# A change to a kernel

A Trainium2 kernel in Tile for eight cores. Each change is traced through the code before it is run; then its result is given, and at the end why.

## The inputs

From the reference program:

~~~python
D_MODEL = 2048
BATCH = 1
SEQ = 256
DEPTH = 1
PLE_DIM = 256
ATTN_HEADS = 8
ATTN_HEAD_DIM = 128
ATTN_BLOCK = 128
MLSTM_HEADS = 4
MLSTM_QK_DIM = 128
MLSTM_V_DIM = 256
MLSTM_CHUNK = 64
CONV_WIDTH = 4
ATTN_WIDTH = ATTN_HEADS * ATTN_HEAD_DIM
MLSTM_QK_WIDTH = MLSTM_HEADS * MLSTM_QK_DIM
MLSTM_WIDTH = MLSTM_HEADS * MLSTM_V_DIM
MIX_WIDTH = ATTN_WIDTH + MLSTM_WIDTH
D_FF = -(-8 * D_MODEL // (3 * 256)) * 256
IN_WIDTHS = (ATTN_WIDTH, ATTN_WIDTH, ATTN_WIDTH, ATTN_HEADS,
             MLSTM_QK_WIDTH, MLSTM_QK_WIDTH, MLSTM_WIDTH, MLSTM_HEADS, MLSTM_HEADS, MLSTM_WIDTH)
IN_COLS = sum(IN_WIDTHS)
EPS = 1e-6
kernel_name = 'fox_mlstm_parallel_hybrid_block'
_first_inputs = setup_float32
_narrow_inputs = setup_float32
~~~

The reference program's inputs, by name, type and shape, before any split over the cores:

~~~text
x: bfloat16 [1, 256, 2048]
p: bfloat16 [1, 1, 256, 256]
w_norm_mix: bfloat16 [1, 2048]
w_in: bfloat16 [1, 2048, 6160]
fox_f_bias: bfloat16 [1, 8]
q_norm_w: bfloat16 [1, 128]
k_norm_w: bfloat16 [1, 128]
mlstm_conv_w: bfloat16 [1, 4, 1024]
mlstm_conv_b: bfloat16 [1, 1024]
mlstm_i_bias: bfloat16 [1, 4]
mlstm_f_bias: bfloat16 [1, 4]
mlstm_out_norm_w: bfloat16 [1, 1024]
w_out: bfloat16 [1, 2048, 2048]
w_norm_ffn: bfloat16 [1, 2048]
w_ffn_gate: bfloat16 [1, 2048, 5632]
w_ffn_up: bfloat16 [1, 2048, 5632]
w_ffn_down: bfloat16 [1, 5632, 2048]
w_norm_ple: bfloat16 [1, 2048]
w_ple_gate: bfloat16 [1, 2048, 2048]
w_ple_proj: bfloat16 [1, 256, 2048]
w_ple_post_norm: bfloat16 [1, 2048]
~~~

## The kernel

This version passes the check below.

~~~python
import concourse.bass as bass
from concourse import mybir
from concourse.replica_groups import get_cc_xor_peer_info, get_hbm_peer
BF = mybir.dt.bfloat16
F32 = mybir.dt.float32
ALU = mybir.AluOpType
ACTF = mybir.ActivationFunctionType
AX = mybir.AxisListType
GROUPS = [list(range(8))]
EPS = 1e-6
QS = 128 ** -0.5
BIG = 1e30
D = 2048
NFF = 704
def input_shard_spec():
    c = ("core_a", "core_b", "hbm")
    q = ("hbm", "core_a", "core_b")
    pair = ("core_a", "core_b")
    return {
        "x": (None, None, "hbm"),
        "w_norm_mix": (None, "hbm"),
        "w_in": (None, "hbm", None),
        "fox_f_bias": (None, c),
        "mlstm_i_bias": (None, pair),
        "mlstm_f_bias": (None, pair),
        "mlstm_out_norm_w": (None, c),
        "w_out": (None, None, q),
        "w_norm_ffn": (None, q),
        "w_ffn_gate": (None, None, c),
        "w_ffn_up": (None, None, c),
        "w_ffn_down": (None, c, None),
        "w_norm_ple": (None, q),
        "w_ple_gate": (None, None, q),
        "w_ple_proj": (None, None, q),
        "w_ple_post_norm": (None, q),
    }
class InOrder:
    def __init__(self, tc, eng):
        self.tc, self.eng, self.last, self.on = tc, eng, None, True
    def __getattr__(self, name):
        fn = getattr(self.eng, name)
        def call(*a, **k):
            one = fn(*a, **k)
            ins = getattr(one, "ins", None)
            if ins is not None:
                if self.on and self.last is not None:
                    self.tc.add_manual_dep(ins, self.last, mybir.DependencyInfo(mybir.DependencyClass.NoSync,
                                                                                mybir.DependencyReason.DATA))
                self.last = ins.name
            return one
        return call
def kernel(tc, ins, outs):
    nc = tc.nc
    out = outs[0][0]
    V, A, PE, GP, SP = nc.vector, nc.scalar, nc.tensor, nc.gpsimd, nc.sync
    with tc.sbuf_pool(name="sb", bufs=1) as sb, tc.sbuf_pool(name="wk", bufs=2) as wk, tc.sbuf_pool(name="ov", bufs=1) as ov, \
            tc.psum_pool(name="ps", bufs=5) as ps, tc.psum_pool(name="pq", bufs=1) as pq, tc.psum_pool(name="pt", bufs=2) as pt:
        def T(name, shape, dt=F32):
            return sb.tile(shape, dt, name=name)
        def O(name, kb, shape, dt=F32):
            return ov.tile(shape, dt, name=name, offset=int(kb * 1024))
        def P(name, shape=(128, 512), dt=F32):
            return ps.tile(list(shape), dt, name=name, tag="acc")
        def PQ(name, shape=(128, 512), dt=F32):
            return pq.tile(list(shape), dt, name=name, tag="own")
        def PT(name, shape, dt=BF):
            return pt.tile(list(shape), dt, name=name, tag="tp")
        mm = PE.matmul
        tsl = [slice(0, 128), slice(128, 256)]
        rvg = T("rvg", [128, 8])
        rvq = [T(f"rvq{t}", [128, 2, 1, 128]) for t in range(2)]
        rvm = [T(f"rvm{t}", [128, 2, 128]) for t in range(2)]
        rvv = [T(f"rvv{t}", [128, 3, 128]) for t in range(2)]
        rvo = [T(f"rvo{t}", [128, 1, 128]) for t in range(2)]
        m1 = [T(f"m1{h}", [128, 256], BF) for h in range(2)]
        e1 = [T(f"e1{h}", [128, 8, 256], BF) for h in range(2)]
        m2 = [T(f"m2{h}", [128, 258 + 4 * h], BF) for h in range(2)]
        e2 = [T(f"e2{h}", [128, 8, 258 + 4 * h], BF) for h in range(2)]
        m3 = [T(f"m3{h}", [128, 8, 256], BF) for h in range(2)]
        e3 = [e1[h][:, :, 0:256] for h in range(2)]
        m4 = [T(f"m4{h}", [128, 258 + 2 * h], BF) for h in range(2)]
        m5 = [T(f"m5{h}", [128, 256], BF) for h in range(2)]
        shared = [rvg[:]] + [r[:] for r in rvq + rvm + rvv + rvo + e1 + e2]
        with tc.collective(replica_groups=GROUPS, shared_outs=shared, sems=21) as cc:
            body(tc, ins, out, T, O, P, PQ, PT, wk, cc, rvg, rvq, rvm, rvv, rvo, m1, e1, m2, e2, m3, e3, m4, m5)
def body(tc, ins, out, T, O, P, PQ, PT, wk, cc, rvg, rvq, rvm, rvv, rvo, m1, e1, m2, e2, m3, e3, m4, m5):
    nc = tc.nc
    GP, SP = nc.gpsimd, nc.sync
    V, A, PE = (InOrder(tc, e) for e in (nc.vector, nc.scalar, nc.tensor))
    mm = PE.matmul
    tsl = [slice(0, 128), slice(128, 256)]
    def swap(i, dst, src, ns=1500):
        for arm in tc.SwitchCoreId([mybir.EngineType.Pool]):
            pr = get_hbm_peer(arm.pa)
            cc.remote_dma(dst, src, remote_sem=cc.sems[i], pid=pr.peer_pid, routing_id=pr.peer_routing_id,
                          dma_engine_mask=pr.peer_dma_mask)
        cc.wait_inc(cc.sems[i], 16, acquire=[dst], expected_ns=ns)
    hist = []
    NOSYNC = mybir.DependencyInfo(mybir.DependencyClass.NoSync, mybir.DependencyReason.DATA)
    SYNC = mybir.DependencyInfo(mybir.DependencyClass.Sync, mybir.DependencyReason.DATA)
    def bulk(dst, src, after=None, depth=4):
        one = SP.dma_start(out=dst, in_=src)
        if hist:
            tc.add_manual_dep(one.ins, hist[-1], NOSYNC)
        if len(hist) >= depth:
            tc.add_manual_dep(one.ins, hist[-depth], SYNC)
        if after is not None:
            tc.add_manual_dep(one.ins, after, SYNC)
        hist.append(one.ins.name)
    xsrc = ins["x"][0].rearrange("(t p) d -> p t d", p=128)
    x = O("x", 24, [128, 2, 1024], BF)
    prm = T("prm", [8, 128], BF)
    bias = T("bias", [128, 3], BF)
    prm2 = T("prm2", [12, 128], BF)
    SP.dma_start(out=x[:, 0, :], in_=xsrc[:, 0, :])
    nc.scalar.dma_start(out=prm[:], in_=ins["w_norm_mix"][0].rearrange("(k p) -> k p", p=128))
    nc.scalar.dma_start(out=x[:, 1, :], in_=xsrc[:, 1, :])
    pid = SP.partition_id()
    j2 = pid // 2
    pidA = nc.scalar.partition_id()
    bA, oA = (pidA + 1) % 2, pidA % 2
    pidV = nc.vector.partition_id()
    jV = pidV // 2
    nc.scalar.preload_act_table_set("natural_log_exp_and_others")
    wsrc = ins["w_in"][0].rearrange("(k p) c -> p k c", p=128)
    wb = {}
    woff = {"aq": 0, "ak": 4, "mq": 8, "mk": 10, "mv": 12, "av": 16, "mo": 20}
    wg = T("wg", [128, 8, 16], BF)
    def load_in(nm, off, n, parts, **how):
        wb[nm] = O("w_" + nm, woff[nm], [128, 8, n], BF)
        m = 8 // parts
        for i in range(parts):
            bulk(wb[nm][:, i * m:(i + 1) * m, :], wsrc[:, i * m:(i + 1) * m, bass.ds(off, n)], **how)
    load_in("aq", j2 * 256, 256, 2)
    for i, goff in enumerate((3072, 5128)):
        SP.dma_start(out=wg[:, :, 8 * i:8 * i + 8], in_=wsrc[:, :, goff:goff + 8])
    load_in("ak", j2 * 256 + 1024, 256, 2)
    load_in("mq", j2 * 128 + 3080, 128, 2)
    load_in("mk", j2 * 128 + 3592, 128, 2)
    load_in("mv", j2 * 256 + 4104, 256, 2)
    load_in("av", j2 * 256 + 2048, 256, 2, depth=2)
    pin = T("pin", [128, 2, 256], BF)
    wpp = T("wpp", [128, 2, 256], BF)
    wo = T("wo", [128, 16, 256], BF)
    wosrc = ins["w_out"][0].rearrange("(k p) c -> p k c", p=128)
    rows = T("rows", [128, 3, 256], BF)
    gsrc = ins["w_ffn_gate"][0].rearrange("(k p) c -> p k c", p=128)
    usrc = ins["w_ffn_up"][0].rearrange("(k p) c -> p k c", p=128)
    wgu = []
    for c0, n in ((0, 384), (384, 320)):
        wgu.append(T(f"wgu{len(wgu)}", [128, 16, 2, n], BF))
    def load_gu(i, k):
        c0, n = ((0, 384), (384, 320))[i]
        bulk(wgu[i][:, k:k + 2, 0, :], gsrc[:, k:k + 2, c0:c0 + n])
        bulk(wgu[i][:, k:k + 2, 1, :], usrc[:, k:k + 2, c0:c0 + n])
    def load_row(i, nm):
        bulk(rows[:, i, :], ins[nm][0:1, :].partition_broadcast(128))
    ident = T("ident", [128, 128])
    with tc.high_priority():
        GP.memset(ident[:], 1.0)
        GP.affine_select(ident[:], ident[:], pattern=[[-1, 128]], compare_op=ALU.is_equal, fill=0.0, base=0,
                         channel_multiplier=1)
    identb = T("identb", [128, 128], BF)
    V.tensor_copy(identb[:], ident[:])
    ones = T("ones", [128, 128])
    V.memset(ones[:], 1.0)
    onesb = T("onesb", [128, 128], BF)
    V.memset(onesb[:], 1.0 / 128)
    onecb = T("onecb", [128, 1], BF)
    V.memset(onecb[:], 1.0)
    zrow = T("zrow", [128, 128])
    V.memset(zrow[:], 0.0)
    epsc = T("epsc", [128, 1])
    V.memset(epsc[:], EPS)
    nhalf = T("nhalf", [128, 8])
    V.memset(nhalf[:], -0.5)
    pidG = GP.partition_id()
    hdG = (pidG // 2) * 128
    for s_ in range(2):
        GP.dma_start(out=prm2[2 + 4 * s_:6 + 4 * s_, :], in_=ins["mlstm_conv_w"][0][:, bass.ds(hdG + 512 * s_, 128)])
        GP.dma_start(out=prm2[10 + s_:11 + s_, :], in_=ins["mlstm_conv_b"][0:1, bass.ds(hdG + 512 * s_, 128)])
    GP.dma_start(out=prm2[0:1, :], in_=ins["q_norm_w"][0:1, :])
    GP.dma_start(out=prm2[1:2, :], in_=ins["k_norm_w"][0:1, :])
    maskp = T("maskp", [128, 128])
    GP.memset(maskp[:], 0.0)
    GP.affine_select(maskp[:], maskp[:], pattern=[[1, 128]], compare_op=ALU.is_ge, fill=BIG, base=0,
                     channel_multiplier=-1)
    maskb = T("maskb", [128, 128], BF)
    GP.memset(maskb[:], 0.0)
    GP.affine_select(maskb[:], maskb[:], pattern=[[-1, 128]], compare_op=ALU.is_ge, fill=-BIG, base=0,
                     channel_multiplier=1)
    up = T("up", [128, 2, 259], BF)
    GP.memset(up[:], 0.0)
    GP.dma_start(out=bias[:, 0:1], in_=ins["fox_f_bias"][0:1, 0:1].partition_broadcast(128))
    GP.dma_start(out=bias[:, 1:2], in_=ins["mlstm_f_bias"][0:1, 0:1].partition_broadcast(128))
    GP.dma_start(out=bias[:, 2:3], in_=ins["mlstm_i_bias"][0:1, 0:1].partition_broadcast(128))
    uext = T("uext", [128, 256])
    nuext = T("nuext", [128, 256])
    GP.memset(uext[:], 1.0)
    GP.affine_select(uext[:, 0:128], uext[:, 0:128], pattern=[[1, 128]], compare_op=ALU.is_ge, fill=0.0, base=0,
                     channel_multiplier=-1)
    onw = T("onw", [128, 128], BF)
    GP.dma_start(out=onw[:], in_=ins["mlstm_out_norm_w"][0:1, :].partition_broadcast(128))
    wu = P("wu")
    for i in range(8):
        mm(wu[:, 0:128], identb[:], identb[:], start=True, stop=True)
    prp = PT("prp", [128, 33])
    PE.transpose(prp[:, 0:8], prm[0:8, :], identb[0:8, 0:8])
    wcol = T("wcol", [128, 8])
    V.tensor_copy(wcol[:], prp[:, 0:8])
    ssx = T("ssx", [128, 2])
    V.scalar_tensor_tensor(m3[0][:, 0:4, :].rearrange("p a b -> p (a b)"), x[:, 0, :], 1.0, x[:, 0, :], ALU.mult, ALU.mult, accum_out=ssx[:, 0:1])
    xhi = O("xhi", 28, [128, 8, 256], BF)
    xlo = O("xlo", 32, [128, 8, 256], BF)
    xt = []
    for i in range(2):
        tp = PT("xt", [128, 4, 256])
        for t in range(2):
            for k in range(4):
                kk = 4 * i + k
                PE.transpose(tp[:, k, tsl[t]], x[:, t, kk * 128:(kk + 1) * 128], identb[:])
        xt.append(tp)
        for k in range(4):
            kk = 4 * i + k
            if i == 0:
                A.activation(xhi[:, kk, :], tp[:, k, :], ACTF.Copy, scale=wcol[:, kk:kk + 1])
            else:
                V.tensor_scalar(xhi[:, kk, :], tp[:, k, :], wcol[:, kk:kk + 1], None, op0=ALU.mult)
    for i in range(2):
        tp = xt[i]
        for k in range(4):
            kk = 4 * i + k
            V.scalar_tensor_tensor(xlo[:, kk, :], tp[:, k, :], wcol[:, kk:kk + 1], xhi[:, kk, :], ALU.mult,
                                   ALU.subtract)
    A.activation(m3[1][:, 0:4, :].rearrange("p a b -> p (a b)"), x[:, 1, :], ACTF.Square, accum_out=ssx[:, 1:2])
    V.tensor_scalar(nuext[:], uext[:], -1.0, None, op0=ALU.mult)
    sg = T("sg", [128, 2, 4])
    go = T("go", [128, 2, 1])
    def proj_gates():
        gp = P("gp")
        for xx in (xhi, xlo):
            if xx is xlo:
                yield
            for t in range(2):
                for k in range(8):
                    mm(gp[:, 16 * t:16 * t + 16], xx[:, k, tsl[t]], wg[:, k, :], start=(t == 0 and xx is xhi and k == 0),
                       stop=(t == 1 and xx is xlo and k == 7))
        gpv = gp[:, 0:32].rearrange("p (t c) -> p t c", t=2)
        V.tensor_copy(sg[:, :, 0:1], gpv[:, :, bass.ds(jV * 2 + (pidV + 1) % 2, 1)])
        V.tensor_copy(sg[:, :, 1:2], gpv[:, :, bass.ds(jV + 12, 1)])
        V.tensor_copy(sg[:, :, 2:3], gpv[:, :, bass.ds(jV + 8, 1)])
        V.tensor_copy(sg[:, :, 3:4], ssx[:].rearrange("p (t c) -> p t c", c=1))
        swap(0, rvg[:], sg[:].rearrange("p t c -> p (t c)"))
        V.tensor_copy(go[:], gpv[:, :, bass.ds(pidV, 1)])
    psq, psm, psv, pso = {}, {}, {}, {}
    def proj_qk(t, i):
        nm = ("aq", "ak")[i]
        if i == 0:
            psq[t] = (P, PQ)[t]("p_qk", [128, 2, 2, 128])
        p_ = psq[t]
        for xx in (xhi, xlo):
            for h in range(2):
                for k in range(8):
                    mm(p_[:, i, h, :], wb[nm][:, k, h * 128:(h + 1) * 128], xx[:, k, tsl[t]],
                       start=(i == 0 and h == 0 and xx is xhi and k == 0), stop=(i == 1 and h == 1 and xx is xlo and k == 7))
                if i == 1 and h == 1 and xx is xlo:
                    s_ = wk.tile([128, 2, 1, 128], F32, name="sq_")
                    A.copy(s_[:], p_[:, :, bass.ds(bA, 1), :])
                    swap(1 + 4 * t, rvq[t][:], s_[:])
                    o_ = psq[t] = wk.tile([128, 2, 1, 128], F32, name="oq_")
                    A.copy(o_[:], p_[:, :, bass.ds(oA, 1), :])
                yield
    def proj_mqk(t):
        p_ = P("p_mqk", [128, 2, 128])
        for i, nm in enumerate(("mq", "mk")):
            for k in range(8):
                mm(p_[:, i, :], wb[nm][:, k, :], xhi[:, k, tsl[t]], start=(k == 0), stop=(k == 7))
            if i == 1:
                s_ = psm[t] = wk.tile([128, 2, 128], F32, name="sm_")
                A.copy(s_[:], p_[:])
                swap(2 + 4 * t, rvm[t][:], s_[:])
            yield
    def proj_v(t):
        p_ = P("p_v", [128, 2, 2, 128])
        for i, nm in enumerate(("mv", "av")):
            for k in range(8):
                mm(p_[:, i, :, :].rearrange("p h c -> p (h c)"), xhi[:, k, tsl[t]], wb[nm][:, k, :], start=(k == 0), stop=(k == 7))
                if k == 3:
                    yield
            if i == 1:
                b_ = psv[t] = wk.tile([128, 2, 2, 1, 128], F32, name="vb_")
                A.copy(b_[:, 0], p_[:, :, bass.ds(bA, 1), :])
                A.copy(b_[:, 1], p_[:, :, bass.ds(oA, 1), :])
                swap(3 + 4 * t, rvv[t][:], b_[:].rearrange("p a b o c -> p (a b o) c")[:, 0:3, :])
            yield
    def proj_o(t):
        p_ = pso[t] = P("p_o", [128, 2, 128])
        for k in range(8):
            mm(p_[:].rearrange("p h c -> p (h c)"), xhi[:, k, tsl[t]], wb["mo"][:, k, :], start=(k == 0), stop=(k == 7))
            if k == 3:
                yield
        s_ = wk.tile([128, 1, 128], F32, name="so_")
        A.copy(s_[:], p_[:, bass.ds(bA, 1), :])
        swap(4 + 4 * t, rvo[t][:], s_[:], None)
        o_ = pso[t] = wk.tile([128, 1, 128], F32, name="oo_")
        A.copy(o_[:], p_[:, bass.ds(oA, 1), :])
        yield
    pc = T("pc", [128, 12])
    wqs = T("wqs", [128, 1])
    hcb = T("hcb", [128, 2])
    dg = T("dg", [128, 8, 128], BF)
    def params():
        prp2 = PT("prp2", [128, 33])
        PE.transpose(prp2[:, 0:12], prm2[:], identb[0:12, 0:12])
        A.copy(pc[:], prp2[:, 0:12])
        V.tensor_scalar(wqs[:], pc[:, 0:1], QS, None, op0=ALU.mult)
        V.tensor_scalar(hcb[:], pc[:, 10:12], -1.0, None, op0=ALU.mult)
        for j in range(8):
            A.activation(dg[:, j, :], identb[:], ACTF.Copy, scale=pc[:, 2 + j:3 + j])
    msx = T("msx", [128, 2])
    emsx = T("emsx", [128, 2])
    rstd = T("rstd", [128, 2])
    nrstd = T("nrstd", [128, 2])
    gt = T("gt", [128, 2, 3])
    lf = T("lf", [128, 2, 2])
    dgr = T("dgr", [128, 2, 128])
    dge = T("dge", [128, 2, 128])
    tmp = {}
    def gates():
        rv = rvg[:].rearrange("p (t c) -> p t c", t=2)
        V.tensor_tensor(msx[:].rearrange("p (t c) -> p t c", c=1), ssx[:].rearrange("p (t c) -> p t c", c=1), rv[:, :, 3:4], ALU.add)
        V.tensor_scalar(msx[:], msx[:], 1.0 / D, EPS, op0=ALU.mult, op1=ALU.add)
        lnx = T("lnx", [128, 2])
        A.activation(lnx[:], msx[:], ACTF.Ln)
        A.activation(rstd[:], lnx[:], ACTF.Exp, scale=-0.5)
        gs_ = tmp["gsum"] = T("gsum", [128, 2, 3])
        V.tensor_tensor(gs_[:, :, 0:1], go[:], rv[:, :, 0:1], ALU.add)
        V.tensor_tensor(gs_[:, :, 1:3], sg[:, :, 1:3], rv[:, :, 1:3], ALU.add)
        V.tensor_scalar(emsx[:], msx[:], EPS, None, op0=ALU.mult)
    def gates2():
        gs_ = tmp["gsum"]
        for t in range(2):
            V.scalar_tensor_tensor(gt[:, t, :], gs_[:, t, :], rstd[:, t:t + 1], bias[:], ALU.mult, ALU.add)
        V.tensor_scalar(nrstd[:], rstd[:], -1.0, None, op0=ALU.mult)
        gab = T("gab", [128, 2, 2])
        A.activation(gab[:], gt[:, :, 0:2], ACTF.Abs)
        gex = T("gex", [128, 2, 2])
        A.activation(gex[:], gab[:], ACTF.Exp, scale=-1.0)
        gln = T("gln", [128, 2, 2])
        A.activation(gln[:], gex[:], ACTF.Ln, bias=1.0)
        for t in range(2):
            V.tensor_scalar(dgr[:, t, :], ident[:], rstd[:, t:t + 1], None, op0=ALU.mult)
            V.tensor_scalar(dge[:, t, :], ident[:], emsx[:, t:t + 1], None, op0=ALU.mult)
        V.scalar_tensor_tensor(lf[:], gt[:, :, 0:2], 0.0, gln[:], ALU.min, ALU.subtract)
    def bc(ap):
        return ap.to_broadcast([128, 128])
    rrow = T("rrow", [128, 256])
    acol = T("acol", [128, 2])
    mrow = T("mrow", [128, 256])
    enm = T("enm", [128, 256])
    enc = T("enc", [128, 2])
    wt = [T("wt0", [128, 1, 128]), T("wt1", [128, 2, 128])]
    def rowscale():
        rrp = P("rrp")
        for t in range(2):
            mm(rrp[:, tsl[t]], ones[:], dgr[:, t, :], start=True, stop=True)
        V.tensor_copy(rrow[:], rrp[:, 0:256])
    ftot = T("ftot", [128, 3])
    def mgates(t):
        ap_ = P("arp")
        f_ = lambda s: bc(lf[:, s, 1:2])
        a, fr = ap_[:, 0:128], ap_[:, 128:256]
        mm(a, f_(t), nuext[:, 0:128], start=True, stop=False)
        mm(a, bc(gt[:, t, 2:3]), ident[:], start=False, stop=True)
        mm(fr, f_(t), uext[:, 0:128], start=True, stop=True)
        mm(ap_[:, 256:257], uext[:, 0:128], lf[:, t, 1:2], start=True, stop=True)
        V.tensor_tensor(acol[:, t:t + 1], gt[:, t, 2:3], ap_[:, 256:257], ALU.subtract)
        tmp["ar", t] = ap_
        mr = mrow[:, tsl[t]]
        if t == 0:
            V.tensor_tensor_scan(mr, a, zrow[:], 0.0, ALU.max, ALU.max)
        else:
            V.tensor_tensor_scan(mr, a, ftot[:, 0:1].to_broadcast([128, 128]), ftot[:, 1:2], ALU.max, ALU.max)
        V.tensor_tensor(wt[t][:, t, :], mr, maskp[:], ALU.add)
        V.tensor_tensor(enm[0:1, tsl[t]], fr[0:1, :], mr[0:1, :], ALU.add)
    def mtotal():
        V.tensor_copy(ftot[:, 0:1], tmp["ar", 0][:, 255:256])
        V.tensor_tensor(ftot[:, 1:2], ftot[:, 0:1], mrow[:, 127:128], ALU.add)
        V.tensor_tensor(ftot[:, 2:3], ftot[:, 0:1], acol[:, 0:1], ALU.add)
    def mgates2(t):
        mr = mrow[:, tsl[t]]
        ap_ = tmp["ar", t]
        A.activation(wt[t][:, t, :], wt[t][:, t, :], ACTF.Exp, scale=-1.0, bias=acol[:, t:t + 1])
        A.activation(enm[0:1, tsl[t]], enm[0:1, tsl[t]], ACTF.Exp, scale=-1.0)
        if t == 1:
            A.activation(wt[1][:, 0, :], mr, ACTF.Exp, scale=-1.0, bias=ftot[:, 2:3])
    def menm(t):
        ap_ = tmp["ar", t]
        mm(ap_[:, 260:261], enm[0:1, tsl[t]], ones[0:1, 0:1], start=True, stop=True)
        V.tensor_copy(enc[:, t:t + 1], ap_[:, 260:261])
    def put_stat(m, c, s_):
        V.tensor_copy(m[:, c:c + 1], s_)
        V.tensor_tensor(m[:, c + 1:c + 2], s_, m[:, c:c + 1], ALU.subtract)
    qk = T("qk", [128, 2, 256])
    def qkn1(t):
        qr = tmp["qr", t] = wk.tile([128, 2, 128], F32, name="qr")
        V.tensor_tensor(qr[:].rearrange("p i (o c) -> p i o c", o=1), psq[t][:], rvq[t][:], ALU.add)
        tmp["gate"] = V.last
        sq = wk.tile([128, 2, 128], BF, name="sq")
        A.activation(sq[:], qr[:], ACTF.Square)
        tmp["sq", t] = sq
    def qkn1b(t):
        sq = tmp["sq", t]
        qp = tmp["qp", t] = P("qp", [128, 2, 128])
        for i in range(2):
            mm(qp[:, i, :], ones[:], dge[:, t, :], start=True, stop=False)
            mm(qp[:, i, :], onesb[:], sq[:, i, :], start=False, stop=True)
    def qkn2(t):
        qr, qp = tmp["qr", t], tmp["qp", t]
        rq = wk.tile([128, 2, 128], F32, name="rq")
        A.activation(rq[:], qp[:], ACTF.Ln)
        A.activation(rq[:], rq[:], ACTF.Exp, scale=-0.5)
        for i in range(2):
            V.scalar_tensor_tensor(qk[:, i, tsl[t]], qr[:, i, :], wqs[:] if i == 0 else pc[:, 1:2], rq[:, i, :],
                                   ALU.mult, ALU.mult)
    vm = T("vm", [128, 2, 257])
    V.memset(vm[:], 1.0)
    va = T("va", [128, 2, 128], BF)
    xs = T("xs", [128, 2, 256], BF)
    def xslice():
        V.tensor_copy(xs[:], x[:, :, bass.ds(jV * 256, 256)])
    def v_sum(t):
        b_ = psv[t][:].rearrange("p a b o c -> p (a b o) c")
        vs = wk.tile([128, 3, 128], F32, name="vs")
        V.tensor_tensor(vs[:, 1:3, :], b_[:, 2:4, :], rvv[t][:, 0:2, :], ALU.add)
        V.tensor_tensor(vs[:, 0, :], b_[:, 0, :], rvv[t][:, 2, :], ALU.add)
        A.activation(vm[:, t, 0:256], vs[:, 0:2, :], ACTF.Copy, scale=rstd[:, t:t + 1])
        A.activation(va[:, t, :], vs[:, 2, :], ACTF.Copy, scale=rstd[:, t:t + 1])
    atn = {}
    def lg1(t):
        n = 128 * (t + 1)
        lp = tmp["lp", t] = P("lp")
        mm(lp[:, 0:n], bc(lf[:, 0, 0:1]), nuext[:, 0:n], start=True, stop=False)
        if t == 1:
            mm(lp[:, 128:256], bc(lf[:, 1, 0:1]), nuext[:, 0:128], start=False, stop=False)
        mm(lp[:, t * 128:n], identb[:], maskb[:], start=False, stop=False)
        mm(lp[:, 0:n], qk[:, 0, tsl[t]], qk[:, 1, 0:n], start=False, stop=True)
    def lg2(t):
        n = 128 * (t + 1)
        lp = tmp["lp", t]
        nmx = wk.tile([128, 1], F32, name="nmx")
        V.tensor_reduce(nmx[:], lp[:, 0:n], axis=AX.X, op=ALU.max, negate=True)
        pr = wk.tile([128, 256], F32, name="pr")
        rs = wk.tile([128, 1], F32, name="rs")
        A.activation(pr[:, 0:n], lp[:, 0:n], ACTF.Exp, bias=nmx[:], accum_out=rs[:])
        tmp["pr", t] = pr, rs
    def lg3(t):
        n = 128 * (t + 1)
        pr, rs = tmp["pr", t]
        V.reciprocal(rs[:], rs[:])
        pb = wk.tile([128, 256], BF, name="pb")
        V.tensor_scalar(pb[:, 0:n], pr[:, 0:n], rs[:], None, op0=ALU.mult)
        atn[t] = pb
    def attn_pt(t):
        pb = atn[t]
        ptt = PT("ptt", [128, 2, 128])
        for s in range(t + 1):
            PE.transpose(ptt[:, s, :], pb[:, s * 128:(s + 1) * 128], identb[:])
        pbt = wk.tile([128, 2, 128], BF, name="pbt")
        V.tensor_copy(pbt[:, 0:t + 1, :], ptt[:, 0:t + 1, :])
        atn[t] = pbt
    def attn_pv(t):
        pbt = atn[t]
        op = P("op")
        for s in range(t + 1):
            mm(op[:, 0:128], va[:, s, :], pbt[:, s, :], start=(s == 0), stop=(s == t))
        A.copy(m1[t][:, 0:128], op[:, 0:128])
    mqk = T("mqk", [128, 2, 256], BF)
    st = [T("st0", [128, 1, 128]), T("st1", [128, 2, 128])]
    def cv1(t):
        us = wk.tile([128, 2, 128], F32, name="us")
        V.tensor_tensor(us[:], psm[t][:], rvm[t][:], ALU.add)
        V.tensor_tensor(up[:, :, 3 + 128 * t:131 + 128 * t], us[:], rrow[:, tsl[t]].rearrange("p (o c) -> p o c", o=1).to_broadcast([128, 2, 128]), ALU.mult)
    def cvz(t):
        zp = tmp["zp", t] = P("zp", [128, 2, 128])
        for i in range(2):
            for j in range(4):
                mm(zp[:, i, :], dg[:, 4 * i + j, :], up[:, i, j + 128 * t:j + 128 * t + 128], start=(j == 0), stop=(j == 3))
    def cv2(t):
        zp = tmp["zp", t]
        th = tmp["th", t] = wk.tile([128, 2, 128], F32, name="th")
        for i in range(2):
            A.activation(th[:, i, :], zp[:, i, :], ACTF.Exp, scale=-1.0, bias=hcb[:, i:i + 1])
        V.tensor_scalar(th[:], th[:], 1e18, None, op0=ALU.min)
        A.activation(th[:], th[:], ACTF.Ln, bias=1.0)
        A.activation(th[:], th[:], ACTF.Exp, scale=-1.0)
    def cv3(t):
        zp, th = tmp["zp", t], tmp["th", t]
        for i in range(2):
            V.scalar_tensor_tensor(mqk[:, i, tsl[t]], zp[:, i, :], pc[:, 10 + i:11 + i], th[:, i, :], ALU.add, ALU.mult)
    def scores(t):
        sp = P("sp", [128, 2, 128])
        for s in range(t + 1):
            mm(sp[:, s, :], mqk[:, 1, tsl[s]], mqk[:, 0, tsl[t]], start=True, stop=True)
        V.scalar_tensor_tensor(st[t][:], sp[:, 0:t + 1, :], QS, wt[t][:], ALU.mult, ALU.mult)
    def nd1(t):
        nd = tmp["nd", t] = P("nd")
        for s in range(t + 1):
            mm(nd[:, 0:257], st[t][:, s, :], vm[:, s, :], start=(s == 0), stop=(s == t))
    def nd2(t):
        nd = tmp["nd", t]
        hd = tmp["hd", t] = wk.tile([128, 8], F32, name="hd")
        V.tensor_scalar(hd[:, 0:1], nd[:, 256:257], -1.0, enc[:, t:t + 1], op0=ALU.mult, op1=ALU.max)
        V.tensor_tensor(hd[:, 1:2], nd[:, 256:257], hd[:, 0:1], ALU.max)
        V.reciprocal(hd[:, 2:3], hd[:, 1:2])
        hsq = wk.tile([128, 256], F32, name="hsq", tag="junk")
        A.activation(hsq[:], nd[:, 0:256], ACTF.Square, scale=hd[:, 2:3], accum_out=hd[:, 3:4])
        A.activation(hd[:, 4:5], hd[:, 3:4], ACTF.Ln, scale=1.0 / 256, bias=epsc[:])
        A.activation(hd[:, 5:6], hd[:, 4:5], ACTF.Exp, scale=-0.5)
        tmp["exp", t] = A.last
    def nd3(t):
        nd, hd = tmp["nd", t], tmp["hd", t]
        V.tensor_tensor(hd[:, 6:7], hd[:, 2:3], hd[:, 5:6], ALU.mult)
        g = tmp["g", t] = wk.tile([128, 128], BF, name="g")
        V.scalar_tensor_tensor(g[:], nd[:, 128:256], hd[:, 6:7], tmp["mog", t][:], ALU.mult, ALU.mult)
    def og1(t):
        mog = tmp["mog", t] = wk.tile([128, 128], F32, name="mog")
        V.tensor_tensor(mog[:].rearrange("p (o c) -> p o c", o=1), pso[t][:], rvo[t][:], ALU.add)
    def og2(t):
        mog = tmp["mog", t]
        A.activation(mog[:], mog[:], ACTF.Exp, scale=nrstd[:, t:t + 1])
    def og3(t):
        mog = tmp["mog", t]
        V.tensor_scalar(mog[:], mog[:], 1e18, None, op0=ALU.min)
        A.activation(mog[:], mog[:], ACTF.Ln, bias=1.0)
        A.activation(mog[:], mog[:], ACTF.Exp, scale=-1.0)
    def og4(t):
        mog = tmp["mog", t]
        V.tensor_tensor(mog[:], mog[:], onw[:], ALU.mult)
    def mout(t):
        gT = PT("gT", [128, 128])
        PE.transpose(gT[:], tmp["g", t][:], identb[:])
        V.tensor_copy(m1[t][:, 128:256], gT[:])
    er = T("er", [128, 2, 256])
    def ebranch():
        ptp = PT("ptp", [128, 2, 256])
        for t in range(2):
            for k in range(2):
                PE.transpose(ptp[:, k, tsl[t]], pin[:, t, k * 128:(k + 1) * 128], identb[:])
        pT = T("pT", [128, 2, 256], BF)
        A.copy(pT[:], ptp[:])
        yield
        for t in range(2):
            ep = P("ep")
            for k in range(2):
                mm(ep[:, 0:256], pT[:, k, tsl[t]], wpp[:, k, :], start=(k == 0), stop=(k == 1))
            A.copy(er[:, t, :], ep[:, 0:256])
            junk2 = wk.tile([128, 256], F32, name="junk2", tag="junk")
            ess = wk.tile([128, 1], F32, name="ess")
            A.activation(junk2[:], er[:, t, :], ACTF.Square, accum_out=ess[:])
            put_stat(m2[1], 258 + 2 * t, ess[:])
    def bcast(i, dst, src):
        cc.remote_dma_broadcast_einops(dst, src, remote_sem=cc.sems[9 + i], repeat="R p f -> S p R f")
        cc.wait_inc(cc.sems[9 + i], 16, acquire=[dst])
    def a2a(i, dst, src):
        n_ = cc.remote_dma_broadcast_einops(dst, src[:], remote_sem=cc.sems[9 + i], rearrange="R p S f -> S p R f")
        cc.wait_inc(cc.sems[9 + i], n_, acquire=[dst])
    def kslot(e, k):
        kb = k // 2
        return e[:, (kb % 4) * 2 + kb // 4, (k % 2) * 128:(k % 2) * 128 + 128]
    def qblk(r):
        return (r % 2) * 4 + r // 2
    def stat(name, ap, cnt, n_, act_=False, after=None):
        r = T(name, [128, n_])
        V.tensor_scalar(r[:], ap, 1.0 / cnt, EPS, op0=ALU.mult, op1=ALU.add)
        if act_:
            A.activation(r[:], r[:], ACTF.Ln)
            A.activation(r[:], r[:], ACTF.Exp, scale=-0.5)
        else:
            one = GP.tensor_tensor(r[:], r[:], nhalf[:, 0:n_], ALU.pow)
            if after is not None:
                tc.add_manual_dep(one.ins, after.ins.name, NOSYNC)
        return r
    x2 = T("x2", [128, 2, 256])
    x2h = T("x2h", [128, 2, 256], BF)
    x2l = T("x2l", [128, 2, 256], BF)
    rb = T("rb", [128, 2, 128])
    def half_out(h):
        e = e1[h]
        pa = tmp["pa", h] = PQ("pa")
        mm(pa[:, 0:256], identb[:], xs[:, h, :], start=True, stop=False)
        for r in range(8):
            mm(pa[:, 0:256], e[:, r, 0:128], wo[:, r, :], start=False, stop=False)
            got = PE.last
        for r in range(8):
            mm(pa[:, 0:256], e[:, r, 128:256], wo[:, 8 + r, :], start=False, stop=(r == 7))
        return got
    def send_x2(h):
        pa = tmp["pa", h]
        tail = send_norm(pa[:, 0:256], rows[:, 0, :], m2[h], True)
        yield
        tail()
        bcast(2 + h, e2[h][:], m2[h][:])
    def keep_x2(h):
        pa = tmp["pa", h]
        A.copy(x2[:, h, :], pa[:, 0:256])
        V.tensor_copy(x2h[:, h, :], x2[:, h, :])
        V.tensor_tensor(x2l[:, h, :], x2[:, h, :], x2h[:, h, :], ALU.subtract)
    def send_norm(src, wrow, m, split=False):
        xw = wk.tile([128, 256], BF, name="xw")
        V.tensor_tensor(xw[:], src, wrow, ALU.mult)
        junk3 = wk.tile([128, 256], F32, name="junk3", tag="junk")
        ss = wk.tile([128, 1], F32, name="ss")
        A.activation(junk3[:], src, ACTF.Square, accum_out=ss[:])
        def tail():
            tp = PT("tp2", [128, 256])
            for i in range(2):
                PE.transpose(tp[:, i * 128:(i + 1) * 128], xw[:, i * 128:(i + 1) * 128], identb[:])
            V.tensor_copy(m[:, 0:256], tp[:])
            put_stat(m, 256, ss[:])
        if split:
            return tail
        tail()
    def rowstat(name, e, after=None):
        s = wk.tile([128, 1], F32, name="s_" + name)
        V.tensor_reduce(s[:], e[:, :, 256:258], axis=AX.XY, op=ALU.add)
        return stat(name, s[:], D, 1, after=after)
    act = O("act", 24, [128, 2, 6, 128], BF)
    def gu_scale(h):
        r2 = rowstat(f"r2{h}", e2[h])
        dgx = tmp["dgx", h] = wk.tile([128, 128], F32, name="dgx")
        V.tensor_scalar(dgx[:], ident[:], r2[:], None, op0=ALU.mult)
    def gu_scale2(h):
        rp = P("rp")
        mm(rp[:, 0:128], ones[:], tmp["dgx", h][:], start=True, stop=True)
        V.tensor_copy(rb[:, h, :], rp[:, 0:128])
    def eweight():
        for t in range(2):
            ess = wk.tile([128, 1], F32, name="ess2")
            V.tensor_reduce(ess[:], e2[1][:, :, 258 + 2 * t:260 + 2 * t], axis=AX.XY, op=ALU.add)
            re = stat(f"re{t}", ess[:], D, 1)
            V.tensor_scalar(re[:], re[:], 0.5, None, op0=ALU.mult)
            V.scalar_tensor_tensor(er[:, t, :], er[:, t, :], re[:], rows[:, 2, :], ALU.mult, ALU.mult)
    def gu_out(h, j, gu):
        gs = wk.tile([128, 2, 128], F32, name="gs")
        sl = wk.tile([128, 128], F32, name="sl")
        V.tensor_tensor(gs[:], gu[:], rb[:, h:h + 1, :].to_broadcast([128, 2, 128]), ALU.mult)
        A.activation(sl[:], gs[:, 0, :], ACTF.Silu)
        V.tensor_tensor(act[:, h, j, :], sl[:], gs[:, 1, :], ALU.mult)
    def gu_head(h):
        e = e2[h]
        held = []
        for j in range(3):
            if j == 2:
                gu_scale(h)
            gu = P("gu", [128, 2, 128])
            held.append(gu)
            for i in range(2):
                for k in range(16):
                    mm(gu[:, i, :], wgu[0][:, k, i, j * 128:(j + 1) * 128], kslot(e, k), start=(k == 0), stop=(k == 15))
                    if k == 7:
                        yield
                if j == 2 and i == 0:
                    gu_scale2(h)
                    gu_out(h, 0, held[0])
                    gu_out(h, 1, held[1])
                yield
        gu_out(h, 2, held[2])
    def gu_last(h):
        e = e2[h]
        w = wgu[1][:].rearrange("p k i c -> p k (i c)")
        gs = wk.tile([128, 5, 128], F32, name="gs5", bufs=1)
        sl = wk.tile([128, 3, 128], F32, name="sl3", bufs=1)
        for i0, i1 in ((0, 2), (2, 5)):
            gu = P("gu", [128, i1 - i0, 128])
            for i in range(i0, i1):
                for k in range(16):
                    mm(gu[:, i - i0, :], w[:, k, i * 128:(i + 1) * 128], kslot(e, k), start=(k == 0), stop=(k == 15))
                    if k == 7:
                        yield
                yield
            V.tensor_tensor(gs[:, i0:i1, :], gu[:], rb[:, h:h + 1, :].to_broadcast([128, i1 - i0, 128]), ALU.mult)
            if i0 == 0:
                A.activation(sl[:, 0:2, :], gs[:, 0:2, :], ACTF.Silu)
            else:
                A.activation(sl[0:64, 2, :], gs[0:64, 2, :], ACTF.Silu)
        lo, hi = slice(0, 64), slice(64, 128)
        for n, (gp_, gi, up_, ui) in enumerate(((lo, 0, hi, 2), (hi, 0, lo, 3), (lo, 1, hi, 3), (hi, 1, lo, 4), (lo, 2, hi, 4))):
            V.tensor_tensor(act[gp_, h, 3 + n // 2, :], sl[gp_, gi, :], gs[up_, ui, :], ALU.mult)
    def down(h, c):
        dp = P("dp")
        for j in range(6):
            kk = 128 if j < 5 else 64
            mm(dp[:], act[0:kk, h, j, :], wd[0:kk, j, c * 512:(c + 1) * 512], start=(j == 0), stop=(j == 5))
        b = c // 2
        j0 = 2 * (c % 2)
        dst = m3[h][:].rearrange("p (j b) f -> p b j f", b=2)[:, b, j0:j0 + 2, :]
        src = dp[:].rearrange("p (j f) -> p j f", j=2)
        if c % 2 == 0:
            A.copy(dst, src)
        else:
            V.tensor_copy(dst, src)
    def down_piece(p):
        for b, s0, s1 in ((0, 0, 4), (1, 0, 2), (1, 2, 4)):
            n = (s1 - s0) * 128
            dp = P("dp")
            for j in range(6):
                kk = 128 if j < 5 else 64
                src = wd[0:kk, j, b * 1024:(b + 1) * 1024].rearrange("q (s f) -> q s f", f=256)[:, s0:s1, p * 128:(p + 1) * 128]
                mm(dp[:, 0:n].rearrange("q (s f) -> q s f", f=128), act[0:kk, 1, j, :], src, start=(j == 0), stop=(j == 5))
            dst = m3[1][:].rearrange("p (j b) f -> p b j f", b=2)[:, b, s0:s1, p * 128:(p + 1) * 128]
            src = dp[:, 0:n].rearrange("q (s f) -> q s f", f=128)
            if s0 == 0:
                A.copy(dst, src)
            else:
                V.tensor_copy(dst, src)
        a2a((5, 10)[p], e3[1][:, :, p * 128:(p + 1) * 128], m3[1][:, :, p * 128:(p + 1) * 128])
    x3 = T("x3", [128, 2, 256])
    ss3 = T("ss3", [128, 2])
    def x3_piece(p):
        c = slice(p * 128, (p + 1) * 128)
        o = p * 130
        xp = P("xp")
        mm(xp[:, 0:128], identb[:], x2h[:, 1, c], start=True, stop=False)
        mm(xp[:, 0:128], identb[:], x2l[:, 1, c], start=False, stop=False)
        for r in range(8):
            mm(xp[:, 0:128], identb[:], e3[1][:, r, c], start=False, stop=(r == 7))
        xw = wk.tile([128, 128], BF, name="xw3")
        V.tensor_tensor(xw[:], xp[:, 0:128], rows[:, 1, c], ALU.mult)
        junk = wk.tile([128, 128], F32, name="junk4", tag="junk")
        ss = wk.tile([128, 1], F32, name="ss4")
        A.activation(junk[:], xp[:, 0:128], ACTF.Square, accum_out=ss[:])
        yield
        tp = PT("tp3", [128, 128])
        PE.transpose(tp[:], xw[:], identb[:])
        V.tensor_copy(m4[1][:, o:o + 128], tp[:])
        put_stat(m4[1], o + 128, ss[:])
        bcast((7, 11)[p], e2[1][:, :, o:o + 130], m4[1][:, o:o + 130])
        A.copy(x3[:, 1, c], xp[:, 0:128])
    ple = {}
    def ple_piece(p):
        e = e2[1]
        o = p * 130
        if p == 0:
            ple[0], ple[1] = PQ("zp3"), P("zp3")
            V.tensor_reduce(ss3[:, 0:1], e[:, :, 128:130], axis=AX.XY, op=ALU.add)
            V.tensor_scalar(ss3[:, 0:1], ss3[:, 0:1], 4.0 / D, 4.0 * EPS, op0=ALU.mult, op1=ALU.add)
        for c in range(2):
            for kb in range(8):
                r = (kb % 4) * 2 + kb // 4
                mm(ple[c][:, 0:128], e[:, r, o:o + 128], wpg[:, 2 * kb + p, c * 128:(c + 1) * 128],
                   start=(p == 0 and kb == 0), stop=(p == 1 and kb == 7))
    def ple_end():
        r3 = T("r31", [128, 1])
        V.tensor_reduce(ss3[:, 1:2], e2[1][:, :, 258:260], axis=AX.XY, op=ALU.add)
        V.tensor_scalar(r3[:], ss3[:, 1:2], 4.0 / D, ss3[:, 0:1], op0=ALU.mult, op1=ALU.add)
        GP.tensor_tensor(r3[:], r3[:], nhalf[:, 0:1], ALU.pow)
        tg = wk.tile([128, 256], F32, name="tg")
        for p in range(2):
            c = slice(p * 128, (p + 1) * 128)
            A.activation(tg[:, c], ple[p][:, 0:128], ACTF.Tanh, scale=r3[:])
            V.tensor_tensor(tg[:, c], tg[:, c], er[:, 1, c], ALU.mult)
            V.tensor_tensor(e1[1][:, 0, c], tg[:, c], x3[:, 1, c], ALU.add)
        send_out(1)
    def half_x3(h):
        V.tensor_reduce(x3[:, h, :], e3[h].rearrange("p r c -> p c r"), axis=AX.X, op=ALU.add)
        V.tensor_tensor(x3[:, h, :], x3[:, h, :], x2[:, h, :], ALU.add)
        tail = send_norm(x3[:, h, :], rows[:, 1, :], m4[h], True)
        yield
        tail()
        bcast(6 + h, e2[h][:, :, 0:258], m4[h][:])
    def half_ple(h):
        e = e2[h]
        zp = tmp["zp2"] = P("zp2")
        for k in range(16):
            mm(zp[:, 0:256], kslot(e, k), wpg[:, k, :], start=(k == 0), stop=(k == 15))
            yield
    def ple_scale(h):
        r3 = tmp["r3", h] = rowstat(f"r3{h}", e2[h])
        V.tensor_scalar(r3[:], r3[:], 0.5, None, op0=ALU.mult)
    def ple_tanh(h):
        tg = tmp["tg", h] = wk.tile([128, 256], F32, name="tg")
        A.activation(tg[:], tmp["zp2"][:, 0:256], ACTF.Tanh, scale=tmp["r3", h][:])
    def ple_out(h):
        tg = tmp["tg", h]
        V.scalar_tensor_tensor(tg[:], tg[:], 1.0, er[:, h, :], ALU.add, ALU.mult)
        V.tensor_tensor(e1[h][:, 0, :], tg[:], x3[:, h, :], ALU.add)
    def send_out(h):
        sem = cc.sems[17 + h]
        for arm in tc.SwitchCoreId([mybir.EngineType.Pool]):
            r = arm.logical % 8
            peers = [get_cc_xor_peer_info(arm.logical - r + i, i, node_id_4=arm.node_id_4) for i in range(8)]
            if r:
                cc.remote_dma(e1[h][:, r, :], e1[h][:, 0, :], remote_sem=sem, pid=peers[r].peer_pid,
                              routing_id=peers[r].peer_routing_id, dma_engine_mask=peers[r].peer_dma_mask)
            else:
                n = sum(bin(p.peer_dma_mask).count("1") for p in peers[1:])
                cc.wait_inc(sem, n, acquire=[e1[h][:, 1:8, :]], expected_ns=1500)
        for b in range(2):
            eng = SP if b == 0 or h == 0 else nc.scalar
            eng.dma_start(out=out[h * 128:(h + 1) * 128, b * 1024:(b + 1) * 1024].rearrange("p (j f) -> p j f", j=4),
                          in_=e1[h][:].rearrange("p (j b) f -> p b j f", b=2)[:, b, :, 0:256])
    def run(g):
        for _ in g:
            pass
    def second():
        for g in (proj_qk(1, 0), proj_qk(1, 1), proj_mqk(1), proj_v(1), proj_o(1)):
            yield from g
    rest = second()
    def fill(n):
        for _ in range(n):
            next(rest, None)
    V.on = A.on = False
    def step(g, n):
        for _ in range(n):
            next(g, None)
    gq, gg = proj_qk(0, 0), proj_gates()
    step(gq, 2)
    step(gg, 1)
    fill(2)
    params()
    run(gq)
    run(gg)
    V.on = A.on = True
    run(proj_qk(0, 1))
    gates()
    run(proj_mqk(0))
    gates2()
    load_in("mo", j2 * 256 + 5136, 256, 2, depth=2)
    for i in range(4):
        bulk(wo[:, 4 * i:4 * i + 4, :], wosrc[:, 4 * i:4 * i + 4, :], depth=3)
    load_row(0, "w_norm_ffn")
    for k in range(0, 16, 2):
        load_gu(0, k)
    bulk(pin[:], ins["p"][0, 0].rearrange("(t p) d -> p t d", p=128))
    bulk(wpp[:], ins["w_ple_proj"][0].rearrange("(k p) c -> p k c", p=128))
    for k in range(0, 16, 2):
        load_gu(1, k)
    load_row(1, "w_norm_ple")
    load_row(2, "w_ple_post_norm")
    gv = proj_v(0)
    step(gv, 2)
    rowscale()
    step(gv, 1)
    qkn1(0)
    run(gv)
    qkn1b(0)
    cv1(0)
    cvz(0)
    qkn2(0)
    cv2(0)
    v_sum(0)
    mgates(0)
    go_ = proj_o(0)
    step(go_, 1)
    mgates2(0)
    cv3(0)
    run(go_)
    lg1(0)
    lg2(0)
    scores(0)
    menm(0)
    og1(0)
    og2(0)
    og3(0)
    lg3(0)
    fill(2)
    nd1(0)
    nd2(0)
    fill(1)
    attn_pt(0)
    og4(0)
    xslice()
    nd3(0)
    fill(1)
    attn_pv(0)
    fill(1)
    mout(0)
    bcast(0, e1[0][:], m1[0][:])
    mtotal()
    fill(1)
    mgates(1)
    mgates2(1)
    fill(3)
    half_out(0)
    sx = send_x2(0)
    next(sx)
    fill(1)
    qkn1(1)
    run(sx)
    fill(2)
    qkn1b(1)
    cv1(1)
    qkn2(1)
    cvz(1)
    cv2(1)
    fill(5)
    menm(1)
    lg1(1)
    cv3(1)
    lg2(1)
    gA = gu_head(0)
    step(gA, 1)
    scores(1)
    lg3(1)
    v_sum(1)
    og1(1)
    og2(1)
    og3(1)
    step(gA, 1)
    attn_pt(1)
    step(gA, 1)
    nd1(1)
    attn_pv(1)
    nd2(1)
    og4(1)
    nd3(1)
    keep_x2(0)
    step(gA, 5)
    mout(1)
    V.on = A.on = False
    bcast(1, e1[1][:], m1[1][:])
    one = nc.scalar.preload_act_table_set("silu_and_others")
    for nm in (A.last, tmp["exp", 1]):
        tc.add_manual_dep(one.ins, nm, NOSYNC)
    wd = O("wd", 0, [128, 6, D], BF)
    dsrc = ins["w_ffn_down"][0]
    for c in range(2):
        for i in range(6):
            kk = 128 if i < 5 else 64
            bulk(wd[0:kk, i, c * 1024:(c + 1) * 1024], dsrc[i * 128:i * 128 + kk, c * 1024:(c + 1) * 1024])
    wpg = O("wpg", 28, [128, 16, 256], BF)
    pgsrc = ins["w_ple_gate"][0].rearrange("(k p) c -> p k c", p=128)
    for i in range(4):
        bulk(wpg[:, 4 * i:4 * i + 4, :], pgsrc[:, 4 * i:4 * i + 4, :])
    eb = ebranch()
    next(eb)
    step(gA, 2)
    run(eb)
    run(gA)
    gA = gu_last(0)
    step(gA, 1)
    half_out(1)
    sx = send_x2(1)
    next(sx)
    step(gA, 2)
    run(sx)
    keep_x2(1)
    run(gA)
    gB = gu_head(1)
    step(gB, 2)
    for c in range(4):
        down(0, c)
    a2a(4, e3[0], m3[0])
    step(gB, 2)
    eweight()
    step(gB, 4)
    gx = half_x3(0)
    next(gx)
    run(gB)
    gB = gu_last(1)
    run(gx)
    run(gB)
    ple_scale(0)
    zp2 = half_ple(0)
    step(zp2, 7)
    down_piece(0)
    V.on = A.on = True
    down_piece(1)
    g0, g1 = x3_piece(0), x3_piece(1)
    next(g0)
    step(zp2, 4)
    run(g0)
    run(zp2)
    ple_tanh(0)
    next(g1)
    run(g1)
    ple_out(0)
    send_out(0)
    ple_piece(0)
    V.tensor_tensor(x3[:, 1, :], x3[:, 1, :], er[:, 1, :], ALU.add)
    wu = P("wu")
    for i in range(12):
        mm(wu[:, 0:128], identb[:], identb[:], start=True, stop=True)
    ple_piece(1)
    ple_end()
~~~

## The check

Each version is built for the chip and then run in the instruction-level simulator with its race detector on. The run must end, and the outputs must be finite and agree with the reference within bounds. A version can fail by a data race, a semaphore race, a deadlock, NaN or inf, wrong values, a read of memory that it has not written, or a refusal by the build. The simulator fills memory that was never written with NaN and refuses most reads of bytes that still belong to an earlier tile. Tile gives a tile its slot at its first write; tiles of one tag take their slots in the order in which the code first writes them, while other ready work may be reordered; a deadlock over slots is found when the kernel is built. The race detector takes semaphore waits and drains, with what follows from them, as order. Queue order serves between TensorE's matmuls and transposes, except in the row-tile case below; on another engine it does not order a compute instruction's write after an earlier compute instruction's read, whatever the distance. It also counts as data races, when nothing orders them, two engines on one PSUM bank and 32-partition quadrant, reads included; two matmuls from different row tiles of one tiling mode into one bank and quadrant; and two Pool instructions in which different Q7 cores both read or both write the same 16 partitions, the cores being counted from each operand's start partition. A wait on an engine's compute instruction covers its earlier compute instructions. Most reads of SBUF or PSUM bytes last written under another tensor's name are refused, padding included.

## Change 1, to the kernel above

~~~diff
--- before.py
+++ after.py
@@ -398,9 +398,8 @@
         ap_ = tmp["ar", t]
         mm(ap_[:, 260:261], enm[0:1, tsl[t]], ones[0:1, 0:1], start=True, stop=True)
         V.tensor_copy(enc[:, t:t + 1], ap_[:, 260:261])
-    def put_stat(m, c, s_):
-        V.tensor_copy(m[:, c:c + 1], s_)
-        V.tensor_tensor(m[:, c + 1:c + 2], s_, m[:, c:c + 1], ALU.subtract)
+    def f32(m, c):
+        return m[..., c:c + 2].bitcast(F32)
     qk = T("qk", [128, 2, 256])
     def qkn1(t):
         qr = tmp["qr", t] = wk.tile([128, 2, 128], F32, name="qr")
@@ -556,11 +555,10 @@
                 mm(ep[:, 0:256], pT[:, k, tsl[t]], wpp[:, k, :], start=(k == 0), stop=(k == 1))
             A.copy(er[:, t, :], ep[:, 0:256])
             junk2 = wk.tile([128, 256], F32, name="junk2", tag="junk")
-            ess = wk.tile([128, 1], F32, name="ess")
-            A.activation(junk2[:], er[:, t, :], ACTF.Square, accum_out=ess[:])
-            put_stat(m2[1], 258 + 2 * t, ess[:])
+            A.activation(junk2[:], er[:, t, :], ACTF.Square, accum_out=f32(m2[1], 258 + 2 * t))
     def bcast(i, dst, src):
-        cc.remote_dma_broadcast_einops(dst, src, remote_sem=cc.sems[9 + i], repeat="R p f -> S p R f")
+        raw = mybir.dt.uint16
+        cc.remote_dma_broadcast_einops(dst.bitcast(raw), src.bitcast(raw), remote_sem=cc.sems[9 + i], repeat="R p f -> S p R f")
         cc.wait_inc(cc.sems[9 + i], 16, acquire=[dst])
     def a2a(i, dst, src):
         n_ = cc.remote_dma_broadcast_einops(dst, src[:], remote_sem=cc.sems[9 + i], rearrange="R p S f -> S p R f")
@@ -610,20 +608,18 @@
         xw = wk.tile([128, 256], BF, name="xw")
         V.tensor_tensor(xw[:], src, wrow, ALU.mult)
         junk3 = wk.tile([128, 256], F32, name="junk3", tag="junk")
-        ss = wk.tile([128, 1], F32, name="ss")
-        A.activation(junk3[:], src, ACTF.Square, accum_out=ss[:])
+        A.activation(junk3[:], src, ACTF.Square, accum_out=f32(m, 256))
         def tail():
             tp = PT("tp2", [128, 256])
             for i in range(2):
                 PE.transpose(tp[:, i * 128:(i + 1) * 128], xw[:, i * 128:(i + 1) * 128], identb[:])
             V.tensor_copy(m[:, 0:256], tp[:])
-            put_stat(m, 256, ss[:])
         if split:
             return tail
         tail()
     def rowstat(name, e, after=None):
         s = wk.tile([128, 1], F32, name="s_" + name)
-        V.tensor_reduce(s[:], e[:, :, 256:258], axis=AX.XY, op=ALU.add)
+        V.tensor_reduce(s[:], f32(e, 256), axis=AX.XY, op=ALU.add)
         return stat(name, s[:], D, 1, after=after)
     act = O("act", 24, [128, 2, 6, 128], BF)
     def gu_scale(h):
@@ -637,7 +633,7 @@
     def eweight():
         for t in range(2):
             ess = wk.tile([128, 1], F32, name="ess2")
-            V.tensor_reduce(ess[:], e2[1][:, :, 258 + 2 * t:260 + 2 * t], axis=AX.XY, op=ALU.add)
+            V.tensor_reduce(ess[:], f32(e2[1], 258 + 2 * t), axis=AX.XY, op=ALU.add)
             re = stat(f"re{t}", ess[:], D, 1)
             V.tensor_scalar(re[:], re[:], 0.5, None, op0=ALU.mult)
             V.scalar_tensor_tensor(er[:, t, :], er[:, t, :], re[:], rows[:, 2, :], ALU.mult, ALU.mult)
@@ -651,7 +647,7 @@
         e = e2[h]
         held = []
         for j in range(3):
-            if j == 2:
+            if j == 2 and h == 0:
                 gu_scale(h)
             gu = P("gu", [128, 2, 128])
             held.append(gu)
@@ -728,13 +724,11 @@
         xw = wk.tile([128, 128], BF, name="xw3")
         V.tensor_tensor(xw[:], xp[:, 0:128], rows[:, 1, c], ALU.mult)
         junk = wk.tile([128, 128], F32, name="junk4", tag="junk")
-        ss = wk.tile([128, 1], F32, name="ss4")
-        A.activation(junk[:], xp[:, 0:128], ACTF.Square, accum_out=ss[:])
+        A.activation(junk[:], xp[:, 0:128], ACTF.Square, accum_out=f32(m4[1], o + 128))
         yield
         tp = PT("tp3", [128, 128])
         PE.transpose(tp[:], xw[:], identb[:])
         V.tensor_copy(m4[1][:, o:o + 128], tp[:])
-        put_stat(m4[1], o + 128, ss[:])
         bcast((7, 11)[p], e2[1][:, :, o:o + 130], m4[1][:, o:o + 130])
         A.copy(x3[:, 1, c], xp[:, 0:128])
     ple = {}
@@ -743,7 +737,7 @@
         o = p * 130
         if p == 0:
             ple[0], ple[1] = PQ("zp3"), P("zp3")
-            V.tensor_reduce(ss3[:, 0:1], e[:, :, 128:130], axis=AX.XY, op=ALU.add)
+            V.tensor_reduce(ss3[:, 0:1], f32(e, 128), axis=AX.XY, op=ALU.add)
             V.tensor_scalar(ss3[:, 0:1], ss3[:, 0:1], 4.0 / D, 4.0 * EPS, op0=ALU.mult, op1=ALU.add)
         for c in range(2):
             for kb in range(8):
@@ -752,7 +746,7 @@
                    start=(p == 0 and kb == 0), stop=(p == 1 and kb == 7))
     def ple_end():
         r3 = T("r31", [128, 1])
-        V.tensor_reduce(ss3[:, 1:2], e2[1][:, :, 258:260], axis=AX.XY, op=ALU.add)
+        V.tensor_reduce(ss3[:, 1:2], f32(e2[1], 258), axis=AX.XY, op=ALU.add)
         V.tensor_scalar(r3[:], ss3[:, 1:2], 4.0 / D, ss3[:, 0:1], op0=ALU.mult, op1=ALU.add)
         GP.tensor_tensor(r3[:], r3[:], nhalf[:, 0:1], ALU.pow)
         tg = wk.tile([128, 256], F32, name="tg")
@@ -760,6 +754,8 @@
             c = slice(p * 128, (p + 1) * 128)
             A.activation(tg[:, c], ple[p][:, 0:128], ACTF.Tanh, scale=r3[:])
             V.tensor_tensor(tg[:, c], tg[:, c], er[:, 1, c], ALU.mult)
+        for p in range(2):
+            c = slice(p * 128, (p + 1) * 128)
             V.tensor_tensor(e1[1][:, 0, c], tg[:, c], x3[:, 1, c], ALU.add)
         send_out(1)
     def half_x3(h):
@@ -952,13 +948,16 @@
     for c in range(4):
         down(0, c)
     a2a(4, e3[0], m3[0])
+    V.on = True
     step(gB, 2)
     eweight()
+    gu_scale(1)
     step(gB, 4)
     gx = half_x3(0)
     next(gx)
     run(gB)
     gB = gu_last(1)
+    step(gB, 4)
     run(gx)
     run(gB)
     ple_scale(0)
~~~

### Trace

1. The hunks in order.
 - `put_stat` goes; `f32(m, c)` gives an F32 view of two bf16 columns.
 - `ebranch`: square sums go straight to `m2[1]` columns 258..261; tile `ess` goes.
 - `bcast`: source and destination are bitcast to uint16.
 - `send_norm`: `accum_out` goes to columns 256..257 of `m2[h]` or `m4[0]`; tile `ss` goes.
 - `rowstat`, `eweight`: reduce the F32 view of `e2`.
 - `gu_head`: `gu_scale` inside only for h == 0.
 - `x3_piece`: stat to `m4[1]` columns 128 and 258.
 - `ple_piece`, `ple_end`: F32 reads at 128 and 258; the final adds move to a second loop.
 - Driver: `V.on = True` earlier, `gu_scale(1)` after `eweight()`, `step(gB, 4)` before `run(gx)`.

2. Are any callers of `put_stat` left? The printed calls were in `ebranch`, `send_norm` and `x3_piece`, and the diff removes all three. `f32` is defined in `body` before any of them is called.

3. Are the F32 views aligned? A bf16 column c starts at byte 2c: 256 gives 512, 258 gives 516, 260 gives 520, 128 gives 256. Received rows are 258 columns = 516 bytes for `e2[0]` and 262 columns = 524 bytes for `e2[1]`; these are 129 and 131 fp32 steps. All are multiples of 4, as the Trainium skill's operand-start rule on the SBUF page asks. The view of `[128, 8, 2]` becomes `[128, 8, 1]`, and the XY reduce still gives `[128, 1]`.

4. Is each byte of the messages written before it is sent?
 - `m2[0]`, 258 columns: 0..255 by `V.tensor_copy(m[:, 0:256], tp[:])`, 256..257 by the accumulator.
 - `m2[1]`, 262 columns: the same, plus 258..259 and 260..261 by the two trips of `ebranch`, which ends at `run(eb)` before `send_x2(1)` is built.
 - `m4[0]`, 258 columns: by `send_norm`.
 - `m4[1]`, 260 columns: p=0 fills 0..127 and 128..129, p=1 fills 130..257 and 258..259; each `bcast` sends its 130 columns.
 The copies and the accumulators touch disjoint bytes of one tile. The send depends on both engines through Tile's access tracking.

5. Could the low half of an fp32 sum look like a bf16 NaN or be altered by the transfer? Its 16 bits are arbitrary, so a bf16 view might hold a NaN pattern. `dst.bitcast(raw), src.bitcast(raw)` carries both sides as uint16 with no cast. Matmul reads stop before the stat: `kslot` covers 0..255, and `ple_piece` reads `o:o + 128`, that is 0..127 and 130..257. No bf16 arithmetic meets the raw halves.

6. Do values change? Before, a sum went as a bf16 head plus a bf16 remainder, and sixteen numbers were added. Now eight fp32 numbers are added, which is more precise. Writer and reader columns agree: 256 with `rowstat`, 258 + 2t with `eweight`, 128 and 258 with the `ss3` reads.

7. Semaphores: the broadcast shapes are unchanged because uint16 has the width of bf16, and the waits still take 16 on the same `cc.sems[9 + i]`. Whether the collective helper takes a bitcast view of a shared output is not printed; the view keeps shape and bytes.

8. Is `tmp["dgx", 1]` there before `gu_scale2(1)`? `gu_head` yields four times per j. `step(gB, 2)` twice finishes j=0; then `eweight()` and `gu_scale(1)` are built; `step(gB, 4)` finishes j=1; `run(gB)` enters j=2 and calls `gu_scale2(1)` after its i=0. `dgx` is therefore made first. The moved read of `e2[1]` 256..257 follows the acquire of broadcast 3.

9. May a peer overwrite `e2[1]` stats while they are read? Broadcast 11 covers columns 130..259. A peer sends it only after its `x3_piece(1)` has used this core's second all-to-all piece from `down_piece(1)`. That piece needs `act[:, 1]`, which needs `rb[:, 1]`, made by a VectorE copy after `eweight` and `gu_scale(1)` in the now fixed queue. The dependent act write also has the stat as data through `dgx`. A wait on that VectorE work covers the earlier reads.

10. Does `V.on = True` close a cycle? The VectorE order becomes: `down(0, 3)` copy, `eweight`, `gu_scale(1)`, first part of `half_x3(0)`, `rb` copy, `gu_out` 0, 1, 2, the `tp2` copy, `gu_last`. The reduce of `e3[0]` waits for all-to-all 4 from every core. Those sends need only the `down(0, c)` copies, which come before the chain on each core. GpSimd's pow in `stat` may stand behind that wait in Pool's queue, yet the wait's increments do not depend on it. There is no loop.

11. PSUM slots, tag "acc", 5 buffers: gu j=0, j=1, j=2, `rp`, then `gu_last`'s first tile make five. Its second tile takes the slot of gu j=0, freed by `gu_out(1, 0, ...)`, which precedes the `tp2` copy on VectorE. `gu_out` needs `rb`, whose `rp` matmul precedes these on PE. After `step(gB, 4)` `gu_last(1)` has issued i=0 and i=1, 32 matmuls, and its scaling is built after `run(gx)`. PE then meets the `tp2` transposes, waiting on `xw`, which VectorE made earlier. `gs5` has one buffer, and its last user `gu_last(0)` is long past.

12. Which waits went with the removed VectorE copies? Only ACT → VectorE on `ss`; the send now waits on ACT directly. In `ple_end` both halves of `tg` are multiplied, then added; the same tiles and bytes are used, and `send_out(1)` still follows both adds.

13. Weighing: no race, cycle or unwritten byte was found. The riskiest new access is the ScalarE accumulator written through an F32 view into a bf16 message and read after a raw broadcast. The lines `c:c + 2].bitcast(F32)` at even columns and the uint16 bitcast in `bcast` close it. What remains is builder acceptance of the views, which the printed lines do not decide. The forecast is a pass.

Verdict before the run: it passes the check (chance of passing: 82 in 100).

### Result

The version passed the check.

## Why change 1 passed

A near version produced NaN or inf:

~~~text
concourse.bass_interp.WorkerFailure: Worker process crashed during simulation: 4 (exit code 1), 6 (exit code 1), 7 (exit code 1)
Worker 4 raised bass_rust.NonfiniteError: m20_125 has 1 nan elements, 0.0030281007751937986%
(The other workers' errors are in this exception's `raised`, and on stderr.)
~~~

From that version to this one:

~~~diff
--- before.py
+++ after.py
@@ -558,5 +558,6 @@
             A.activation(junk2[:], er[:, t, :], ACTF.Square, accum_out=f32(m2[1], 258 + 2 * t))
     def bcast(i, dst, src):
-        cc.remote_dma_broadcast_einops(dst, src, remote_sem=cc.sems[9 + i], repeat="R p f -> S p R f")
+        raw = mybir.dt.uint16
+        cc.remote_dma_broadcast_einops(dst.bitcast(raw), src.bitcast(raw), remote_sem=cc.sems[9 + i], repeat="R p f -> S p R f")
         cc.wait_inc(cc.sems[9 + i], 16, acquire=[dst])
     def a2a(i, dst, src):
~~~

Every row sum in `m2` and `m4` now travels as one fp32 number in two bf16 columns, and the low 16 bits of a finite fp32 sum can be a bf16 NaN pattern. The high half of a finite sum cannot.

The near version differs only in the broadcast line, `cc.remote_dma_broadcast_einops(dst, src, ...)`, where both sides were still bf16. Its message gives 1 NaN element at 0.0030281 percent, which is 1 in 33024 = 128 × 258, the shape of `m2[0]`, made by `T(f"m2{h}", [128, 258 + 4 * h], BF)`. The name `m20_125` fits that tile. The element must be the low half, in column 256: columns 0 to 255 go into matmuls, and the repaired run's outputs are finite. The deciding rule comes from the message and the diff: the run stops on a nonfinite element that such a broadcast sends in a float type.

With `dst.bitcast(raw), src.bitcast(raw)` the same 16-bit words move as uint16, so no float is judged. Afterwards the stat columns are read only through `f32(...)`; the matmuls read columns 0 to 255, or 0 to 127 and 130 to 257 in the split message.

The other risk is the peer overwrite of stats in `e2[1]`. `V.on = True` puts `eweight()` and `gu_scale(1)` before the `rb` copy on which the later sends depend.

On a chip. No chip run of this version is shown, and a pass in the simulator leaves that open.

The trace in hindsight. Step 5 decided it: it names the NaN pattern in the fp32 half and closes it with the uint16 views.

Step 10 is false in "may stand behind that wait in Pool's queue": `cc.wait_inc` is called there without `block_collective=True`, so it executes nothing and holds no engine. Later accesses to the `acquire` buffer wait. Its finding of no cycle stands.

Step 11's "takes the slot of gu j=0" is a guess: the `rb` copy, built before `gu_out(1, 0, ...)`, frees the slot of `rp` first. Either slot is free in time.

Step 12's "Only ACT → VectorE on `ss`" is too narrow: the second instruction of `put_stat` also read what its first wrote, and the third `ss` tile in `send_norm` reused a slot that VectorE had read. Those orders went too, and nothing is left that needs them.

Step 7 left open whether the helper takes a bitcast view of a shared output; the pass settles that the build and simulator do.

To carry over. When fp32 bits are packed into columns of a bf16 tile, check that every transfer and read of those columns uses an integer or fp32 view, because half of a finite fp32 value can be a bf16 NaN pattern.
